# A change to a kernel

A Trainium2 kernel in raw Bass. Each change is traced through the code before it is run; then its result is given, and at the end why.

## The inputs

From the reference program:

~~~python
D_MODEL = 1024
BATCH = 1
SEQ = 2048
DEPTH = 1
DEC_BATCH = 8
DEC_SEQ = 1
PAST_LEN = 1024
PAGE_SIZE = 128
DN_HEADS = 4
DN_DK = 128
DN_DV = 128
CONV_W = 4
CHUNK = 64
AT_HEADS = 8
AT_HD = 64
DIL_PAIRS = ((128, 1), (512, 4), (2048, 16))
WIN_MAX = max(w for w, _ in DIL_PAIRS)
BAND_BLK = 128
NUM_BUCKETS = 32
MAX_DIST = 2048
FFN_HIDDEN = -(-8 * D_MODEL // (3 * 256)) * 256
PLE_DIM = 256
RMS_EPS = 1e-6
DN_QK = DN_HEADS * DN_DK
DN_V = DN_HEADS * DN_DV
CONV_CH = 2 * DN_QK + DN_V
AT_W = AT_HEADS * AT_HD
MIX_W = DN_V + AT_W
IN_SPLITS = (CONV_CH, CONV_CH + DN_V, CONV_CH + DN_V + DN_HEADS, CONV_CH + DN_V + 2 * DN_HEADS,
             CONV_CH + DN_V + 2 * DN_HEADS + AT_W, CONV_CH + DN_V + 2 * DN_HEADS + 2 * AT_W)
IN_COLS = CONV_CH + DN_V + 2 * DN_HEADS + 3 * AT_W
kernel_name = 'hybrid_gated_delta_dilated_swa_step'
~~~

The reference program's inputs, by name, type and shape:

~~~text
x_prompt: float32 [1, 2048, 1024]
x_sample: float32 [8, 1, 1024]
cache_conv: float32 [1, 8, 3, 1536]
state_delta: float32 [1, 8, 4, 128, 128]
cache_win_k: float32 [1, 8, 1024, 8, 64]
cache_win_v: float32 [1, 8, 1024, 8, 64]
p_prompt: float32 [1, 1, 2048, 256]
p_sample: float32 [1, 8, 1, 256]
rel_bias: float32 [32, 8]
g_pre_mix: float32 [1, 1024]
w_in: float32 [1, 1024, 3592]
conv_w: float32 [1, 4, 1536]
a_log: float32 [1, 4]
dt_bias: float32 [1, 4]
g_dn_out: float32 [1, 128]
w_out: float32 [1, 1024, 1024]
g_post_mix: float32 [1, 1024]
g_pre_ffn: float32 [1, 1024]
w_gate_up: float32 [1, 1024, 5632]
w_down: float32 [1, 2816, 1024]
g_post_ffn: float32 [1, 1024]
w_ple_proj: float32 [1, 256, 1024]
w_ple_gate: float32 [1, 1024, 1024]
g_ple: float32 [1, 1024]
~~~

## The kernel

This version passes the check below. Parts that the changes do not touch are left out, as marked.

~~~python
from contextlib import ExitStack
import numpy as np
import concourse.bass as bass
from concourse import mybir
F32 = mybir.dt.float32
F32R = mybir.dt.float32r
ALU = mybir.AluOpType
ACT = mybir.ActivationFunctionType
AX_X = mybir.AxisListType.X
P = 128
D = 1024
S = 2048
NSAMP = 8
TB = 412
NB = 5
TOK = NB * TB
KD = D // P
HEADS, DK = 4, 128
AH, HD = 8, 64
FF = 2816
KF = FF // P
PLE = 256
KP = PLE // P
EPS = 1e-6
BIG = 1e30
# ... lines 26 to 33 stand in the diff
        return ctx.enter_context(nc.psum_tensor(name, shape, dtype))
    def sem(name):
        semaphores.append(nc.alloc_semaphore(name))
        return semaphores[-1]
    def clear():
        nc.clear_and_free_semaphores(semaphores)
        nc.all_engine_barrier()
    ctx.callback(clear)
    return sbuf, psum, sem
# ... lines 43 to 57 left out
def norm_and_input_projection(nc, t):
    with ExitStack() as ctx:
        sbuf, psum, sem = allocators(nc, ctx)
# ... lines 61 to 63 left out
        w_raw = sbuf("pa_w", [P, 2, KD * P], F32)
        w_hi = sbuf("pa_whi", [P, 2, KD * P], F32R)
        w_lo = sbuf("pa_wlo", [P, 2, KD * P], F32R)
        rstd = sbuf("pa_rstd", [P, TOK], F32)
        gain = sbuf("pa_gain", [P, KD], F32)
        eps = sbuf("pa_eps", [P, 1], F32)
        ones_mean = sbuf("pa_ones", [P, P], F32)
# ... lines 71 to 76 left out
        squares_done = sem("pa_squares_done")
        adds_done = sem("pa_adds_done")
        halves_summed = sem("pa_halves_summed")
        roots_done = sem("pa_roots_done")
# ... lines 81 to 84 left out
        w_loaded = [sem(f"pa_w_loaded{par}") for par in range(2)]
        w_hi_done = sem("pa_w_hi_done")
        w_lo_done = sem("pa_w_lo_done")
# ... lines 88 to 115 left out
        def _(sp):
            def load_w(c, par):
                sp.dma_start(w_raw[:, par, :], t["w_in"][c]).then_inc(w_loaded[par], 16)
# ... lines 119 to 217 left out
        def _(act):
# ... lines 219 to 231 left out
            def square(u):
                act.wait_ge(h_lo_done, u + 1)
                act.activation(xh[u % RING], xh[u % RING], ACT.Square).then_inc(squares_done, 1)
            def root(b):
                act.wait_ge(halves_summed, 2 * b + 2)
                act.activation(rstd[:, block_cols(b)], ps[:, MEAN_BANK, 0:TB], ACT.Sqrt, bias=eps[:, 0:1]).then_inc(roots_done, 1)
# ... lines 238 to 284 left out
        def _(pe):
# ... lines 286 to 295 left out
            def products(b, bank, par, first=False):
                for k in range(KD):
# ... lines 298 to 300 left out
                    mm = hi_lo_products(pe, ps[:, bank, 0:TB], w_hi[:, par, w], w_lo[:, par, w],
# ... lines 302 to 328 left out
        def _(dve):
# ... lines 330 to 340 left out
            def invert(b):
                dve.wait_ge(roots_done, b + 1)
                dve.reciprocal(rstd[:, block_cols(b)], rstd[:, block_cols(b)]).then_inc(rstd_done, 1)
                dve.wait_ge(rstd_done, b + 1)
# ... lines 345 to 450 left out
def delta_and_attention(nc, t):
    with ExitStack() as ctx:
        sbuf, psum, sem = allocators(nc, ctx)
# ... lines 454 to 483 left out
        gain = sbuf("pb_gain", [P, 1], F32)
        qkv = [sbuf(f"pb_qkv{v}", [P, 2, 12 * P], F32) for v in range(len(DILS))]
        vtok = [sbuf(f"pb_vtok{v}", [P, 2, AH * HD], F32) for v in range(len(DILS))]
        bias = [sbuf(f"pb_bias{v}", [P, 2, AH * 2 * P], F32) for v in range(2)]
# ... lines 488 to 621 left out
        def _(pool):
# ... lines 623 to 640 left out
            def roots(c, n):
# ... lines 642 to 644 left out
                part = slice(4 * n, 4 * n + 4)
# ... lines 646 to 688 left out
        def _(act):
# ... lines 690 to 699 left out
            def square(c, n, first=False):
                if not first:
                    act.wait_ge(roots_done, 2 * (c - 1) + n + 1)
                act.wait_ge(kq_raw_turned, 2 * c + n + 1)
                for h in range(4 * n, 4 * n + 4):
                    m = act.activation(squares[:, h, :], col(bank(n), h % 4), ACT.Square, accum_out=ss[:, h:h + 1])
                m.then_inc(squared, 1)
# ... lines 707 to 718 left out
            def exponents(c, par, j):
                n = c * STEPS + j
                if c < NC:
# ... lines 722 to 725 left out
                    for i, h in enumerate(hs):
                        nm, dn = AH * HD + h, AH * HD + AH + h
                        m = act.activation(keys_seen(e[:, j % 2, :], j)[:, i, :], keys_seen(s[:, j % 2, :], j)[:, i, :], ACT.Exp,
                                           bias=uo[v][:, nm:nm + 1], accum_out=uo[v][:, dn:dn + 1])
                    m.then_inc(exp_done, 1)
            def slot(c, par, j):
# ... lines 732 to 796 left out
        def _(pe):
# ... lines 798 to 854 left out
            def slot(c, par, j):
# ... lines 856 to 999 left out
        def _(dve):
# ... lines 1001 to 1027 left out
            def slot(c, par, jj, j):
# ... lines 1029 to 1154 left out
def bias_rows(t, sbuf, ps, sem):
    NV = len(DILS)
# ... lines 1157 to 1161 left out
    loaded, ones_set, widened, summed, stored = named(sem, "pr_", "loaded ones_set widened summed stored")
    copied = sem("pr_copied")
    def load(sp):
        for half in ROW_HALVES:
# ... lines 1166 to 1175 left out
        for half in ROW_HALVES:
# ... lines 1177 to 1179 left out
        for half in ROW_HALVES:
            dve.tensor_copy(rel_wide[half, :, :],
                            rel[half, :].rearrange("p (h o) -> p h o", o=1).broadcast_to([33, AH, P])).then_inc(widened, 1)
    def pair(n):
# ... lines 1184 to 1205 left out
HB = HEADS * NSAMP
NBH = NSAMP * AH
# ... lines 1208 to 1211 left out
def samples(nc, t):
    with ExitStack() as ctx:
        sbuf, psum, sem = allocators(nc, ctx)
        NV = len(DILS)
# ... lines 1216 to 1223 left out
        eps = sbuf("sd_eps", [P, 1], F32)
# ... lines 1225 to 1230 left out
        gain = sbuf("sd_gain", [P, 1], F32)
        sq = sbuf("sd_sq", [P, 2 * HB], F32)
        root = sbuf("sd_root", [P, 2 * HB], F32)
# ... lines 1234 to 1248 left out
        bias = sbuf("sa_bias", [NBH, NV, P + 1], F32)
# ... lines 1250 to 1259 left out
        loaded, state_loaded, stored = named(sem, "sd_", "loaded state_loaded stored")
# ... lines 1261 to 1442 left out
        def _(dve):
# ... lines 1444 to 1491 left out
            for n in range(NV):
                dve.scalar_tensor_tensor(s[:, FIRST[n]:FIRST[n] + KEYS[n]], ps[0:NBH, 7, FIRST[n]:FIRST[n] + KEYS[n]],
                                         HD ** -0.5, bias[:, n, P - KEYS[n]:P], ALU.mult, ALU.add).then_inc(s_done, 1)
# ... lines 1495 to 1512 left out
            dve.reciprocal(den[:, :], den[:, :]).then_inc(recip_done, 1)
# ... lines 1514 to 1533 left out
            dve.reciprocal(oroot[:, :], oroot[:, :]).then_inc(o_recips, 1)
            dve.wait_ge(o_recips, 1)
            dve.scalar_tensor_tensor(o[:, :], o[:, :], gain[:, 0:1], oroot[:, :], ALU.mult, ALU.mult).then_inc(o_gained, 1)
# ... lines 1537 to 1552 left out
MIX_BLOCKS = ((0, 384), (384, 768), (768, 1152), (1152, 1536), (1536, 1792), (1792, TOK))
NMB = len(MIX_BLOCKS)
MW = 384
NTILE = S // P
USLOTS = 4
MIX_BANKS = 5
W_RING = 4
# ... lines 1560 to 1562 left out
        step(2 * j - 1, 1, False)
        step(2 * j, 0, False)
def wait_at_least(engine, semaphore, value):
    if not isinstance(value, int) or value > 0:
# ... lines 1567 to 1572 stand in the diff
        w_raw = sbuf("mc_w", [P, W_RING, KD * P], F32)
        heads = sbuf("mc_heads", [P, HEADS, MW], F32)
        mix_hi = sbuf("mc_mixhi", [P, 2, KD, MW], F32R)
        w_hi = sbuf("mc_whi", [P, KD, KD * P], F32R)
# ... lines 1577 to 1583 left out
        parts = sbuf("mc_parts", [P, NV, AH], F32)
# ... lines 1585 to 1589 left out
        prod_ps = psum("mc_prod", [P, MIX_BANKS, 512], F32)
        mean_ps = psum("mc_mean", [P, 512], F32)
        turn_ps = psum("mc_turn", [P, 2, 512], F32)
        gain = sbuf("mc_gain", [P, KD], F32)
        eps = sbuf("mc_eps", [P, 1], F32)
        ones_mean = sbuf("mc_ones", [P, P], F32)
# ... lines 1596 to 1601 stand in the diff
         total_done, recip_done, weights_done, scaled01, scaled2, summed01, merged, turned, turned_hi, turned_lo, w_hi_done, w_lo_done,
         heads_hi, heads_lo, samples_hi, samples_lo, prod_done, bank_read, sums_done, means_done, roots_done,
         recips_done, scaled_done, x1_done) = named(sem, "mc_", """const_loaded consts_set heads_loaded samples_loaded
            x_loaded stored max_steps w_ready w_exp parts_done total_done recip_done weights_done scaled01 scaled2 summed01 merged
            turned turned_hi turned_lo w_hi_done w_lo_done heads_hi heads_lo samples_hi samples_lo prod_done bank_read
            sums_done means_done roots_done recips_done scaled_done x1_done""")
        block = ctx.enter_context(nc.Block())
        LAST = NMB - 1
        ALONE = 5
        SAMPLE0 = S - MIX_BLOCKS[LAST][0]
        def width(b):
            return MIX_BLOCKS[b][1] - MIX_BLOCKS[b][0]
        def tiles(b):
            return range(MIX_BLOCKS[b][0] // P, min(MIX_BLOCKS[b][1], S) // P) if b < NMB else range(0)
# ... lines 1616 to 1635 left out
        def _(sp):
            def load_u(i):
                if i >= NTILE:
                    return
                if i >= USLOTS:
                    sp.wait_ge(turned, i - USLOTS + 1)
# ... lines 1642 to 1645 left out
            def load_w(j):
                if j >= W_RING:
                    sp.wait_ge(w_lo_done, j - W_RING + 1)
                sp.dma_start(w_raw[:, j % W_RING, :], t["w_out"][j]).then_inc(w_loaded[j % W_RING], 16)
            def load_heads(b):
                if b:
                    sp.wait_ge(heads_lo, b)
                sp.dma_start(heads[:, :, 0:width(b)],
                             t["mix"].rearrange("k p t -> p k t")[:, 0:HEADS, MIX_BLOCKS[b][0]:MIX_BLOCKS[b][1]]).then_inc(heads_loaded, 16)
            def load_x(b):
                if b:
                    sp.wait_ge(stored, 2 * 16 * b)
                for n, there, here in segments(b):
                    sp.dma_start(x[:, :, here], t["xT"][n][:, :, there]).then_inc(x_loaded, 16)
# ... lines 1660 to 1670 stand in the diff
                if i < 3:
                    load_w(i + 1)
            sp.dma_start(samples[:, :, :], t["mix"].rearrange("k p t -> p k t")[:, HEADS:2 * HEADS, S:TOK]).then_inc(samples_loaded, 16)
            for j in range(W_RING, KD):
                load_w(j)
# ... lines 1676 to 1678 left out
                    load_heads(1)
            load_x(0)
            for b in range(NMB):
# ... lines 1682 to 1687 stand in the diff
                    load_u(i)
                if b:
                    store_x1(b - 1, 1)
                    load_x(b)
                if b + 2 < NMB:
# ... lines 1693 to 1698 stand in the diff
        @block.gpsimd
        def _(pool):
            pool.memset(ones_mean[:, :], 1.0 / D).then_inc(consts_set, 1)
            pool.memset(eps[:, :], EPS).then_inc(consts_set, 1)
            def split_heads(b):
                pool.wait_ge(heads_hi, b + 1)
                pool.tensor_tensor(mix_lo[:, b % 2, 0:HEADS, 0:width(b)], heads[:, :, 0:width(b)],
                                   mix_hi[:, b % 2, 0:HEADS, 0:width(b)].bitcast(F32), ALU.subtract).then_inc(heads_lo, 1)
            def split_w(j):
                pool.wait_ge(w_hi_done, j + 1)
                pool.tensor_tensor(w_lo[:, j, :], w_raw[:, j % W_RING, :], w_hi[:, j, :].bitcast(F32), ALU.subtract).then_inc(w_lo_done, 1)
# ... lines 1710 to 1715 left out
            pool.wait_ge(w_lo_done, ALONE)
# ... lines 1717 to 1731 left out
        def _(act):
# ... lines 1733 to 1737 left out
            def take(i):
                par, cols = place(i)
                act.wait_ge(turned, i + 1)
                act.activation(mix_hi[:, par, HEADS:KD, cols], turn_ps[:, i % 2, :].rearrange("p (n s) -> p n s", n=HEADS),
                               ACT.Copy).then_inc(turned_hi, 1)
            def split_heads(b):
                act.wait_ge(heads_loaded, 16 * b + 16)
                if b >= 2:
                    act.wait_ge(prod_done, (b - 1) * KD)
                act.activation(mix_hi[:, b % 2, 0:HEADS, 0:width(b)], heads[:, :, 0:width(b)], ACT.Copy).then_inc(heads_hi, 1)
            def split_w(j):
                act.wait_ge(w_loaded[j % W_RING], 16 * (j // W_RING + 1))
                act.activation(w_hi[:, j, :], w_raw[:, j % W_RING, :], ACT.Copy).then_inc(w_hi_done, 1)
            def split_samples():
                act.wait_ge(samples_loaded, 16)
                act.wait_ge(prod_done, (LAST - 1) * KD)
                act.activation(mix_hi[:, LAST % 2, HEADS:KD, SAMPLE0:SAMPLE0 + PADS], samples[:, :, :], ACT.Copy).then_inc(samples_hi, 1)
            def evacuate(b, j):
                n = b * KD + j
                act.wait_ge(prod_done, n + 1)
                act.activation(out[b % 2][:, j, 0:width(b)], prod_ps[:, n % MIX_BANKS, 0:width(b)], ACT.Copy)
                if j >= 3:
                    act.wait_ge(sums_done, b * (KD - 1) + (j - 2))
                act.activation(sq[:, j % 2, 0:width(b)] if j else acc[:, 0:width(b)], prod_ps[:, n % MIX_BANKS, 0:width(b)],
                               ACT.Square).then_inc(bank_read, 1)
# ... lines 1763 to 1768 stand in the diff
            split_w(1)
            exponents(1)
            take(0)
# ... lines 1772 to 1781 left out
            for b in range(NMB):
                following = list(tiles(b + 1))
                if following:
                    exponents(following[0] + 2)
                if b:
                    root(b - 1)
                if b >= 2:
                    act.wait_ge(x1_done, 2 * b - 2)
                evacuate(b, 0)
                evacuate(b, 1)
                if 0 < b < LAST:
# ... lines 1793 to 1798 stand in the diff
                        if n:
                            exponents(following[n] + 2)
                    evacuate(b, 2 * n + 2)
# ... lines 1802 to 1807 stand in the diff
            pe.wait_ge(consts_set, 2)
            def turn(i):
                pe.wait_ge(merged, i + 1)
                if i >= 2:
                    pe.wait_ge(turned_lo, i - 1)
                for n in range(4):
                    m = pe.transpose(turn_ps[:, i % 2, n * P:(n + 1) * P], u[:, i % USLOTS, 0, n * P:(n + 1) * P], ident[:, :])
                m.then_inc(turned, 1)
            def mean(b):
                pe.wait_ge(sums_done, b * (KD - 1) + (KD - 1))
                pe.matmul(mean_ps[:, 0:width(b)], ones_mean[:, :], acc[:, 0:width(b)], start=True, stop=True).then_inc(means_done, 1)
            def products(b, j, first=0, last=KD):
                n = b * KD + j
                if b == 0 and first == 0:
                    pe.wait_ge(w_lo_done, j + 1)
                if n >= MIX_BANKS:
                    pe.wait_ge(bank_read, n - MIX_BANKS + 1)
                for k in range(first, last):
                    if j == 0 and k == 0:
                        pe.wait_ge(heads_lo, b + 1)
                    if j == 0 and k == HEADS:
                        pe.wait_ge(turned_lo, tiles(b).stop)
                        if b == LAST:
                            pe.wait_ge(samples_lo, 1)
                    w = slice(k * P, (k + 1) * P)
                    mm = hi_lo_products(pe, prod_ps[:, n % MIX_BANKS, 0:width(b)], w_hi[:, j, w], w_lo[:, j, w],
# ... lines 1834 to 1839 stand in the diff
                    if j == 0:
                        pe.wait_ge(const_loaded, 32)
                    turn(j)
# ... lines 1843 to 1852 left out
            for b in range(1, NMB):
                following = list(tiles(b + 1))
                for j in range(KD):
                    if j == 1:
                        mean(b - 1)
# ... lines 1858 to 1863 stand in the diff
            def maxima(i):
                return u[:, i % USLOTS, :, AH * HD:AH * HD + AH]
            def denominators(i):
                return u[:, i % USLOTS, :, AH * HD + AH:UROW]
            def weigh(i):
                if i >= NTILE:
# ... lines 1870 to 1883 left out
            def merge(i):
# ... lines 1885 to 1888 left out
                dve.tensor_tensor(parts[:, :, :], w, denominators(i), ALU.mult).then_inc(parts_done, 1)
# ... lines 1890 to 1892 left out
                dve.tensor_reduce(total[:, :], parts[:, :, :].rearrange("p v h -> p h v"), AX_X, ALU.add).then_inc(total_done, 1)
                dve.wait_ge(total_done, i + 1)
                dve.reciprocal(total[:, :], total[:, :]).then_inc(recip_done, 1)
# ... lines 1896 to 1909 left out
            def low(i):
                par, cols = place(i)
                dve.wait_ge(turned_hi, i + 1)
                dve.tensor_tensor(mix_lo[:, par, HEADS:KD, cols], turn_ps[:, i % 2, :].rearrange("p (n s) -> p n s", n=HEADS),
                                  mix_hi[:, par, HEADS:KD, cols].bitcast(F32), ALU.subtract).then_inc(turned_lo, 1)
# ... lines 1915 to 1919 left out
            def invert(b):
                dve.wait_ge(roots_done, b + 1)
                dve.reciprocal(rstd[:, 0:width(b)], ssum[:, 0:width(b)]).then_inc(recips_done, 1)
                dve.wait_ge(recips_done, b + 1)
# ... lines 1924 to 1934 left out
            def low_heads():
                dve.wait_ge(heads_hi, 1)
                dve.tensor_tensor(mix_lo[:, 0, 0:HEADS, :], heads[:, :, :], mix_hi[:, 0, 0:HEADS, :].bitcast(F32),
                                  ALU.subtract).then_inc(heads_lo, 1)
            def merge_and_weigh(i):
                if i < NTILE:
                    merge(i)
                weigh(i + 1)
# ... lines 1943 to 1948 stand in the diff
            merge_and_weigh(0)
            split_w(1)
            merge_and_weigh(1)
# ... lines 1952 to 1960 left out
            for b in range(NMB):
                following = list(tiles(b + 1))
# ... lines 1963 to 1980 left out
                for i in following[2:]:
                    merge_and_weigh(i + 1)
                for i in following[1:2]:
# ... lines 1984 to 1998 stand in the diff
PAIRS = 3
FIRST_TOKENS = ((0, TH), (2 * TH, 3 * TH), (4 * TH, TOK - TH))
OVERLAP = 5 * TH - (TOK - TH)
KEPT = 16
NG = PAIRS * KF
L11, L12, L22, L21 = range(4)
S1, S2, S3, S4 = range(4, 8)
W_PIECES = (L11, S1, S2, L12, S3, S4, L22)
W_SUM_ORDER = (S1, S3, S2, S4)
# ... lines 2008 to 2022 stand in the diff
        x_hi = sbuf("gu_xhi", [P, NPC, KD // 2, TH], F32R)
        x_lo = sbuf("gu_xlo", [P, NPC, KD // 2, TH], F32R)
        p1, p5, u2, u3, u4 = (sbuf("gu_" + n, [P, 2, TH], F32) for n in "p1 p5 u2 u3 u4".split())
        row = sbuf("gu_row", [P, 2, 2 * TH], F32)
        rstd = sbuf("gu_rstd", [P, 2, TH], F32)
        gain = sbuf("gu_gain", [P, KD], F32)
        eps = sbuf("gu_eps", [P, 1], F32)
        ones_mean = sbuf("gu_ones", [P, P], F32)
        ps = psum("gu_ps", [P, 8, 512], F32)
# ... lines 2032 to 2048 stand in the diff
        prod_done = sem("gu_prod_done")
        p1_copied, p5_copied, u2_done, c11_done, u3_done, u4_done, c22_done, c12_done, c21_done = named(
            sem, "gu_", "p1_copied p5_copied u2_done c11_done u3_done u4_done c22_done c12_done c21_done")
# ... lines 2052 to 2055 left out
        block = ctx.enter_context(nc.Block())
        def bank(i):
            return ps[:, i, 0:TH]
        MEAN = bank(NPC)
        def w_piece(part, par):
            return w_raw[:, par, part, :] if part < 4 else w_sum[:, part - 4, :]
# ... lines 2062 to 2073 left out
        def add_squares(engine, p, n):
            if n < 2:
                engine.wait_ge(squares_done, 4 * p + 2 * n + 2)
                into, of = parts[:, 4 + n, :, :], parts[:, 6 + n, :, :]
            else:
                engine.wait_ge(squares_added, 4 * (p - 1) + n)
                m = 4 - n
                into, of = parts[:, 4:6, 0:m, :], parts[:, 4:6, m:2 * m, :]
# ... lines 2082 to 2091 stand in the diff
                        first = FIRST_TOKENS[p][blk]
                        sp.dma_start(parts[:, 2 * half + blk, :, :],
                                     t["x1"][:, half * (KD // 2):(half + 1) * (KD // 2), first:first + TH]).then_inc(x_loaded, 16)
            def load_w(g, j, par):
                src = t["w_gate_up"][j] if isinstance(j, int) else t["w_gate_up"][bass.ds(j, 1)].rearrange("o p w -> p (o w)")
                sp.dma_start(w_raw[:, par, :, :].rearrange("p q w -> p (q w)"), src).then_inc(w_loaded[par], 16)
            def store(g, j, par, p):
                row_of = t["a"][j:j + 1] if isinstance(j, int) else t["a"][bass.ds(j, 1)]
                for blk in range(2):
                    sp.wait_ge(acts_done, 2 * g + blk + 1)
                    skip = OVERLAP if blk and p == PAIRS - 1 else 0
# ... lines 2103 to 2113 stand in the diff
                sp.dma_start(t[new][n:n + 1, 0:PAST - 1], t[old][n:n + 1, 1:PAST]).then_inc(shifted, 16)
            for g in range((PAIRS - 1) * KF):
                p, j = divmod(g, KF)
                sp.wait_ge(w_lo_done, NPC * (g + 1))
                load_w(g + 2, (g + 2) % KF, g % 2)
                if j == 1:
                    sp.wait_ge(x_lo_done, NPC * (p + 1))
# ... lines 2121 to 2127 left out
            for j in range(KF - 2):
                g = g0 + j
                sp.wait_ge(w_lo_done, NPC * (g + 1))
                load_w(g + 2, j + 2, g % 2)
                if j == 2:
                    sp.wait_ge(x_lo_done, NPC * PAIRS)
                    sp.dma_start(kept[:, :, :], t["a"].rearrange("k p t -> p k t")[:, 0:KEPT, 0:TB]).then_inc(kept_loaded, 16)
                    sp.dma_start(down_w[:, :, :].rearrange("p h w -> p (h w)"), t["w_down"][0]).then_inc(kept_loaded, 16)
# ... lines 2136 to 2142 left out
        def _(pool):
            pool.memset(ones_mean[:, :], 1.0 / D).then_inc(consts_set, 1)
            pool.memset(eps[:, :], EPS).then_inc(consts_set, 1)
            def low(g, i, par):
                pool.wait_ge(w_hi_done, NPC * g + i + 1)
                pool.tensor_tensor(w_lo[:, i, :], w_piece(W_PIECES[i], par), w_hi[:, i, :].bitcast(F32),
                                   ALU.subtract).then_inc(w_lo_done, 1)
# ... lines 2150 to 2157 left out
            for i in range(NPC):
# ... lines 2159 to 2161 left out
        def _(act):
            act.wait_ge(consts_set, 2)
            def high(g, i, par, first=False):
                part = W_PIECES[i]
                if part < 4:
                    act.wait_ge(w_loaded[par], 16 if first else (g - par) * 8 + 16)
                else:
                    act.wait_ge(w_sums_done, 4 * g + W_SUM_ORDER.index(part) + 1)
                act.activation(w_hi[:, i, :], w_piece(part, par), ACT.Copy).then_inc(w_hi_done, 1)
# ... lines 2171 to 2179 stand in the diff
                act.wait_ge(means_done, 2 * p + blk + 1)
                act.activation(rstd[:, blk, :], MEAN, ACT.Sqrt, bias=eps[:, 0:1]).then_inc(roots_done, 1)
            def high_x(p, i):
                part = X_PIECES[i]
# ... lines 2184 to 2190 stand in the diff
            def work(g, par, place):
                for i in range(NPC):
                    act.wait_ge(prod_done, NPC * g + i + 1)
# ... lines 2194 to 2198 left out
                    if not last_group(g):
                        high(g + 1, i, 1 - par)
                    if at(place, KF - 1):
                        high_x(place[0] + 1, i)
# ... lines 2203 to 2208 left out
                if place is not None:
                    p, j = place
                    if j in (2, 3, 4, 5):
# ... lines 2212 to 2243 stand in the diff
                pe.matmul(MEAN, ones_mean[:, :], parts[:, 4 + blk, 0, :], start=True, stop=True).then_inc(means_done, 1)
            bank_taken = (p1_copied, p5_copied, u2_done, c11_done, u3_done, c12_done, c21_done)
            def product(g, i):
                pe.wait_ge(w_lo_done, NPC * g + i + 1)
                for k in range(KD // 2):
                    w = slice(k * P, (k + 1) * P)
                    mm = hi_lo_products(pe, bank(i), w_hi[:, i, w], w_lo[:, i, w], x_hi[:, i, k, :], x_lo[:, i, k, :],
                                        k == 0, k == KD // 2 - 1)
                mm.then_inc(prod_done, 1)
            def work(g, par, place):
                for i in range(NPC):
                    wait_at_least(pe, bank_taken[i], g)
                    if place is None or place[1] == 0:
                        pe.wait_ge(x_lo_done, NPC * (PAIRS - 1 if place is None else place[0]) + i + 1)
# ... lines 2258 to 2265 stand in the diff
            dve.wait_ge(gain_loaded, 16)
            def invert(p, blk):
                dve.wait_ge(roots_done, 2 * p + blk + 1)
                dve.reciprocal(rstd[:, blk, :], rstd[:, blk, :]).then_inc(recips_done, 1)
            def norm(p, k):
                if k == 0:
                    dve.wait_ge(recips_done, 2 * p + 2)
                slots, kk = slice(k // (KD // 2) * 2, k // (KD // 2) * 2 + 2), k % (KD // 2)
                dve.scalar_tensor_tensor(parts[:, slots, kk, :], parts[:, slots, kk, :], gain[:, k:k + 1], rstd[:, :, :],
                                         ALU.mult, ALU.mult).then_inc(normed, 1)
            def x_sum(p, n):
                out, of, less = ((T1, R12, R11), (T3, R22, R12), (T2, R22, T1), (T4, R21, T2))[n]
                if n == 0:
                    dve.wait_ge(normed, KD * (p + 1))
                elif n >= 2:
                    dve.wait_ge(x_sums_done, 4 * p + (1 if n == 2 else 3))
                dve.tensor_tensor(parts[:, out, :, :], parts[:, of, :, :], parts[:, less, :, :], ALU.subtract).then_inc(x_sums_done, 1)
            def low_x(p, i):
                dve.wait_ge(x_hi_done, NPC * p + i + 1)
                dve.tensor_tensor(x_lo[:, i, :, :], parts[:, X_PIECES[i], :, :], x_hi[:, i, :, :].bitcast(F32),
                                  ALU.subtract).then_inc(x_lo_done, 1)
            def w_sums(g, par, first=False):
                dve.wait_ge(w_loaded[par], 16 if first else (g - par) * 8 + 16)
                wait_at_least(dve, w_lo_done, NPC * g - 1)
# ... lines 2290 to 2296 left out
            def finish(g, par):
                dve.wait_ge(prod_done, NPC * (g + 1))
# ... lines 2299 to 2302 left out
                dve.tensor_tensor(row[:, par, 0:TH], u3[:, par, :], p1[:, par, :], ALU.mult).then_inc(acts_done, 1)
                dve.wait_ge(gates_done, 2 * g + 2)
                dve.tensor_tensor(row[:, par, TH:2 * TH], p5[:, par, :], u4[:, par, :], ALU.mult).then_inc(acts_done, 1)
            def add_sixth(g, par):
                dve.wait_ge(prod_done, NPC * g + 3)
# ... lines 2308 to 2312 left out
            def add_second(g, par):
                dve.wait_ge(prod_done, NPC * g + 4)
                dve.tensor_tensor(p1[:, par, :], bank(3), p1[:, par, :], ALU.add).then_inc(c11_done, 1)
            def add_seventh(g, par):
                dve.wait_ge(prod_done, NPC * g + 5)
# ... lines 2318 to 2320 left out
            def add_third(g, par):
                dve.wait_ge(prod_done, NPC * g + 6)
                dve.wait_ge(u4_done, g + 1)
                dve.tensor_tensor(u4[:, par, :], bank(5), u4[:, par, :], ALU.add).then_inc(c12_done, 1)
            def work(g, par, place):
# ... lines 2326 to 2336 left out
                if turn:
                    low_x(place[0] + 1, 2)
                    low_x(place[0] + 1, 3)
                add_seventh(g, par)
                if turn:
                    low_x(place[0] + 1, 4)
                    low_x(place[0] + 1, 5)
                add_third(g, par)
                if turn:
                    low_x(place[0] + 1, 6)
                if place is not None:
                    p, j = place
                    if j in (12, 13):
                        invert(p + 1, j - 12)
                    if j in (13, 14, 15, 16):
                        norm(p + 1, 2 * (j - 13))
                        norm(p + 1, 2 * (j - 13) + 1)
# ... lines 2354 to 2387 stand in the diff
            low_x(0, 6)
            groups(dve, work)
            finish(NG - 1, 1)
    return kept, down_w
A_PARTS = (0, 4, 10, KEPT, KF)
def down_projection_and_embedding_gate(nc, t, kept, w_raw, kept_scope):
    with ExitStack() as ctx:
        down_scope = ExitStack()
        def down(name, shape, dtype=F32):
            return down_scope.enter_context(nc.sbuf_tensor(name, shape, dtype))
        w_hi = down("pe_whi", [P, 4, KH * P], F32R)
        a_hi = down("pe_ahi", [P, KF, TB], F32R)
        w_lo = down("pe_wlo", [P, 4, KH * P], F32R)
# ... lines 2401 to 2407 left out
        rstd = down("pe_rstd", [P, TB])
# ... lines 2409 to 2411 left out
        sbuf, psum, sem = allocators(nc, ctx)
# ... lines 2413 to 2433 left out
        gain = sbuf("pe_gain", [P, KD], F32)
        ggain = sbuf("pf_gain", [P, KD], F32)
        eps = sbuf("pe_eps", [P, 1], F32)
        ones_mean = sbuf("pe_ones", [P, P], F32)
# ... lines 2438 to 2449 left out
        w_loaded = (sem("pe_w_loaded0"), sem("pe_w_loaded1"))
        w_hi_done = sem("pe_w_hi_done")
        w_lo_done = sem("pe_w_lo_done")
        w_half_read = sem("pe_w_half_read")
        x_loaded = sem("pe_x_loaded")
        prod_done = sem("pe_prod_done")
        bank_read = sem("pe_bank_read")
        sums_done = sem("pe_sums_done")
        means_done = sem("pe_means_done")
        roots_done = sem("pe_roots_done")
        recips_done = sem("pe_recips_done")
        scaled_done = sem("pe_scaled_done")
        x2_done = sem("pe_x2_done")
        stored = sem("pe_stored")
# ... lines 2464 to 2482 left out
        squares_done = sem("pf_squares_done")
# ... lines 2484 to 2495 left out
        LAST = NB - 1
# ... lines 2497 to 2499 left out
        def _(sp):
            sp.dma_start(gain[:, :], t["g_post_ffn"]).then_inc(gain_loaded, 16)
            sp.dma_start(ggain[:, :], t["g_ple"]).then_inc(ggain_loaded, 16)
            def load_w(n, half, j):
                wait_at_least(sp, w_lo_done, 2 * n + (half - 1))
                sp.dma_start(w_raw[:, half, :], t["w_down"][j][:, half * KH * P:(half + 1) * KH * P]
                             ).then_inc(w_loaded[half], 16)
# ... lines 2507 to 2615 left out
        def _(act):
# ... lines 2617 to 2643 left out
            def root(b):
                act.wait_ge(means_done, b + 1)
                act.activation(ssum[:, :], mean_ps[:, 0:TB], ACT.Sqrt, bias=eps[:, 0:1]).then_inc(roots_done, 1)
# ... lines 2647 to 2693 left out
            def square(b, par, j):
                act.wait_ge(gated_done, b * KD + (j + 1))
                if j >= 3:
                    act.wait_ge(gsums_done, b * (KD - 1) + (j - 2))
                act.activation(gsq[:, j % 2, :] if j else gacc[:, :], gated[par][:, j, :], ACT.Square).then_inc(squares_done, 1)
# ... lines 2699 to 2729 left out
        def _(pe):
# ... lines 2731 to 2734 left out
            def block_products(b):
                for j in range(KD):
                    wait_at_least(pe, bank_read, b * KD + (j - 3))
                    for k in range(KF):
# ... lines 2739 to 2746 left out
                        mm = hi_lo_products(pe, prod_ps[:, j % 4, 0:TB], w_hi[:, q, w], w_lo[:, q, w],
# ... lines 2748 to 2760 left out
            def project(b, j, first):
# ... lines 2762 to 2764 left out
                for k in range(KP):
                    w = slice(k * P, (k + 1) * P)
                    mm = hi_lo_products(pe, prod_ps[:, j % 4, 0:TB], wp_hi[:, j, w], wp_lo[:, j, w],
                                        p_hi[:, k, :], p_lo[:, k, :], k == 0, k == KP - 1)
                mm.then_inc(proj_done, 1)
            def gate_products(b, par, first):
# ... lines 2771 to 2777 left out
                for j in range(KD):
# ... lines 2779 to 2785 left out
                    for k in range(KD):
# ... lines 2787 to 2789 left out
                        mm = hi_lo_products(pe, gate_ps[:, j % 2, 0:TB], wg_hi[:, j, w], wg_lo[:, j, w],
# ... lines 2791 to 2797 left out
        def _(dve):
# ... lines 2799 to 2803 left out
            def split_a(b):
                for g in range(KH):
                    if g == FIRST_PAIRS and isinstance(b, int) and b == 0:
                        split_w(1)
                    pair = slice(2 * g, 2 * g + 2)
# ... lines 2809 to 2816 left out
            def invert(b):
                dve.wait_ge(roots_done, b + 1)
                dve.reciprocal(rstd[:, :], ssum[:, :]).then_inc(recips_done, 1)
                dve.wait_ge(recips_done, b + 1)
# ... lines 2821 to 2859 left out
            def add_gate_square(b, j):
                dve.wait_ge(squares_done, b * KD + (j + 1))
# ... lines 2862 to 2864 left out
            def gate_invert(b):
                dve.wait_ge(groots_done, b + 1)
                dve.reciprocal(grstd[:, :], gssum[:, :]).then_inc(grecips_done, 1)
# ... lines 2868 to 2914 left out
def wait_for_caches(nc, shifted):
    with nc.Block() as block:
        @block.sync
        def _(sp):
            sp.wait_ge(shifted, 16 * 2 * NSAMP)
SCRATCH = {"dn": (12, P, S), "dn_samp": (12, P, NSAMP), "z": (4, P, TOK), "at4": (12, P, S), "at16": (12, P, S),
           "ba": (36, TOK), "bias_flat": (len(DILS), FLAT), "U": (len(DILS), S, UROW), "gates": (NC, HEADS * P), "mix": (KD, P, TOK),
           "x1": (P, KD, TOK), "a": (KF, P, TOK), "x2": (NB, P, KD, TB)}
# ... lines 2923 to 2925 left out
def build(nc, t):
    for name, shape in SCRATCH.items():
        t[name] = nc.dram_tensor("scratch_" + name, list(shape), F32, kind="Internal").ap()
    with nc.semaphore("caches_shifted") as shifted:
        norm_and_input_projection(nc, t)
# ... lines 2931 to 2938 stand in the diff
    return np.ascontiguousarray(w.reshape(k, P, n, P).transpose(2, 1, 0, 3)).reshape(n, P, k * P)
def columns_of(g, k):
    return np.ascontiguousarray(g.reshape(k, P).T)
# ... lines 2942 to 3004 left out
~~~

## The check

Each version is built for the chip and then run in the instruction-level simulator with its race detector on. The run must end, and the outputs must be finite and agree with the reference within bounds. A version can fail by a data race, a semaphore race, a deadlock, NaN or inf, wrong values, a read of memory that it has not written, or a refusal by the build. The simulator fills memory that was never written with NaN and refuses most reads of bytes that still belong to an earlier tile.

## Change 1, to the kernel above

~~~diff
--- before.py
+++ after.py
@@ -26,8 +26,8 @@
 DILS = (1, 4, 16)
 UROW = AH * HD + 2 * AH
 PAST = 1024
-def allocators(nc, ctx):
-    semaphores = []
+def allocators(nc, ctx, inherited=()):
+    semaphores = list(inherited)
     def sbuf(name, shape, dtype):
         return ctx.enter_context(nc.sbuf_tensor(name, shape, dtype))
     def psum(name, shape, dtype):
@@ -1567,6 +1567,8 @@
         engine.wait_ge(semaphore, value)
 def merge_and_project(nc, t):
     with ExitStack() as ctx:
+        with nc.sbuf_tensor("gu_parts", [P, 8, KD // 2, TH], F32) as pair, nc.sbuf_tensor("gu_w", [P, 2, 4, HQ], F32) as gate_w:
+            pass
         sbuf, psum, sem = allocators(nc, ctx)
         NV = len(DILS)
         u = sbuf("mc_u", [P, USLOTS, NV, UROW], F32)
@@ -1596,6 +1598,12 @@
         acc = sbuf("mc_acc", [P, MW], F32)
         ssum = sbuf("mc_ssum", [P, MW], F32)
         rstd = sbuf("mc_rstd", [P, MW], F32)
+        pair_gain = sbuf("mc_pair_gain", [P, KD], F32)
+        pair_rstd = sbuf("mc_pair_rstd", [P, 2, TH], F32)
+        pair_loaded = [sem(f"mc_pair_loaded{slot}") for slot in range(4)]
+        pair_gain_loaded = sem("mc_pair_gain_loaded")
+        pair_squares, pair_means, pair_roots, pair_recips, pair_normed, gate_w_loaded = (
+            nc.alloc_semaphore("gu_" + n) for n in "squares_done means_done roots_done recips_done normed w_loaded0".split())
         u_loaded = [sem(f"mc_u_loaded{s}") for s in range(USLOTS)]
         w_loaded = [sem(f"mc_w_loaded{s}") for s in range(W_RING)]
         (const_loaded, consts_set, heads_loaded, samples_loaded, x_loaded, stored, max_steps, w_ready, w_exp, parts_done,
@@ -1660,11 +1668,23 @@
             def store_x1(b, n):
                 sp.wait_ge(x1_done, 2 * b + n + 1)
                 sp.dma_start(t["x1"][:, half(n), MIX_BLOCKS[b][0]:MIX_BLOCKS[b][1]], x[:, half(n), 0:width(b)]).then_inc(stored, 16)
+            def load_pair():
+                sp.wait_ge(turned, NTILE)
+                sp.wait_ge(stored, 2 * 16 * 2)
+                for slot in (0, 2, 1, 3):
+                    half, first = slot // 2, FIRST_TOKENS[0][slot % 2]
+                    sp.dma_start(pair[:, slot, :, :],
+                                 t["x1"][:, half * (KD // 2):(half + 1) * (KD // 2), first:first + TH]).then_inc(pair_loaded[slot], 16)
+            def load_gate_w():
+                sp.wait_ge(prod_done, LAST * KD)
+                sp.wait_ge(heads_lo, NMB)
+                sp.dma_start(gate_w[:, 0, :, :].rearrange("p q w -> p (q w)"), t["w_gate_up"][0]).then_inc(gate_w_loaded, 16)
             load_w(0)
             load_heads(0)
             load_u(0)
             sp.dma_start(ident[:, :], t["consts"][:, 0:P]).then_inc(const_loaded, 16)
             sp.dma_start(gain[:, :], t["g_post_mix"]).then_inc(const_loaded, 16)
+            sp.dma_start(pair_gain[:, :], t["g_pre_ffn"]).then_inc(pair_gain_loaded, 16)
             load_w(1)
             for i in range(1, 4):
                 load_u(i)
@@ -1682,6 +1702,8 @@
                 following = [i + USLOTS for i in tiles(b + 1)]
                 for i in following[:1]:
                     load_u(i)
+                if b == LAST:
+                    load_gate_w()
                 if b:
                     store_x1(b - 1, 0)
                 for i in following[1:2]:
@@ -1693,6 +1715,8 @@
                     load_heads(b + 2)
                 for i in following[2:]:
                     load_u(i)
+                if b == LAST - 1:
+                    load_pair()
             for n in range(2):
                 store_x1(LAST, n)
             sp.wait_ge(stored, 2 * 16 * NMB)
@@ -1763,6 +1787,15 @@
             def root(b):
                 act.wait_ge(means_done, b + 1)
                 act.activation(ssum[:, 0:width(b)], mean_ps[:, 0:width(b)], ACT.Sqrt, bias=eps[:, 0:1]).then_inc(roots_done, 1)
+            def square_pair(n):
+                slot = 2 * (n % 2) + n // 2
+                act.wait_ge(pair_loaded[slot], 16)
+                act.wait_ge(w_lo_done, KD)
+                act.wait_ge(heads_lo, NMB)
+                act.activation(pair[:, 4 + slot, :, :], pair[:, slot, :, :], ACT.Square).then_inc(pair_squares, 1)
+            def root_pair(blk):
+                act.wait_ge(pair_means, blk + 1)
+                act.activation(pair_rstd[:, blk, :], turn_ps[:, blk, 0:TH], ACT.Sqrt, bias=eps[:, 0:1]).then_inc(pair_roots, 1)
             split_w(0)
             split_heads(0)
             exponents(0)
@@ -1793,6 +1826,9 @@
                     split_heads(b + 1)
                 if b == LAST - 1:
                     split_samples()
+                if b == LAST:
+                    square_pair(2)
+                    square_pair(3)
                 for n in range(3):
                     if n < len(following):
                         take(following[n])
@@ -1802,6 +1838,11 @@
                     evacuate(b, 2 * n + 3)
                     if b == 0 and n == 0:
                         split_heads(1)
+                    if b == LAST and n < 2:
+                        root_pair(n)
+                if b == LAST - 1:
+                    square_pair(0)
+                    square_pair(1)
             root(LAST)
         @block.tensor
         def _(pe):
@@ -1834,6 +1875,14 @@
                                         mix_hi[:, b % 2, k, 0:width(b)], mix_lo[:, b % 2, k, 0:width(b)], k == 0, k == KD - 1)
                 if last == KD:
                     mm.then_inc(prod_done, 1)
+            def mean_pair(blk):
+                pe.wait_ge(turned_lo, NTILE)
+                for half in range(2):
+                    pe.wait_ge(pair_squares, 2 * blk + half + 1)
+                    for k in range(KD // 2):
+                        mm = pe.matmul(turn_ps[:, blk, 0:TH], ones_mean[:, :], pair[:, 4 + 2 * half + blk, k, :],
+                                       start=half == 0 and k == 0, stop=half == 1 and k == KD // 2 - 1)
+                mm.then_inc(pair_means, 1)
             for j in range(MIX_BANKS - 1):
                 products(0, j, 0, HEADS)
                 if j < 3:
@@ -1858,6 +1907,8 @@
                     if j in (2, 4, 6) and j // 2 <= len(following):
                         turn(following[j // 2 - 1])
                     products(b, j)
+                    if b == LAST and j in (2, 4):
+                        mean_pair(j // 2 - 1)
             mean(LAST)
         @block.vector
         def _(dve):
@@ -1943,6 +1994,17 @@
             def split_w(j):
                 dve.wait_ge(w_hi_done, j + 1)
                 dve.tensor_tensor(w_lo[:, j, :], w_raw[:, j % W_RING, :], w_hi[:, j, :].bitcast(F32), ALU.subtract).then_inc(w_lo_done, 1)
+            def invert_pair(blk):
+                dve.wait_ge(pair_roots, blk + 1)
+                dve.reciprocal(pair_rstd[:, blk, :], pair_rstd[:, blk, :]).then_inc(pair_recips, 1)
+            def norm_pair(half):
+                dve.wait_ge(pair_gain_loaded, 16)
+                dve.wait_ge(pair_recips, 1)
+                for kk in range(KD // 2):
+                    k = half * (KD // 2) + kk
+                    m = dve.scalar_tensor_tensor(pair[:, 2 * half, kk, :], pair[:, 2 * half, kk, :], pair_gain[:, k:k + 1],
+                                                 pair_rstd[:, 0, :], ALU.mult, ALU.mult)
+                m.then_inc(pair_normed, 2)
             split_w(0)
             low_heads()
             weigh(0)
@@ -1984,15 +2046,23 @@
                     low(i)
                 if b:
                     add_x(b - 1, 1)
+                if b == LAST:
+                    invert_pair(0)
                 add_square(b, 5)
+                if b == LAST:
+                    norm_pair(0)
                 add_square(b, 6)
                 for i in following[2:]:
                     low(i)
+                if b == LAST:
+                    norm_pair(1)
                 add_square(b, 7)
+            invert_pair(1)
             invert(LAST)
             for n in range(2):
                 scale(LAST, n)
                 add_x(LAST, n)
+    return pair, gate_w, pair_rstd, (pair_squares, pair_means, pair_roots, pair_recips, pair_normed, gate_w_loaded)
 KH = KF // 2
 HQ = KD // 2 * P
 TH = 344
@@ -2008,15 +2078,14 @@
 R11, R12, R21, R22, T1, T2, T3, T4 = range(8)
 X_PIECES = (R11, T1, T2, R21, T3, R22, T4)
 NPC = len(W_PIECES)
-def gate_and_up(nc, t, shifted, kept_scope):
+def gate_and_up(nc, t, shifted, kept_scope, first):
     with ExitStack() as ctx:
-        with nc.sbuf_tensor("gu_parts", [P, 8, KD // 2, TH], F32) as parts:
-            pass
+        parts, w_raw, first_rstd, inherited = first
+        squares_done, means_done, roots_done, recips_done, normed, w_loaded0 = inherited
         kept = kept_scope.enter_context(nc.sbuf_tensor("kept", [P, KEPT, TB], F32))
         down_w = kept_scope.enter_context(nc.sbuf_tensor("down_w", [P, 2, KH * P], F32))
-        sbuf, psum, sem = allocators(nc, ctx)
-        sbuf("gu_to_w", [P, 8 * (KD // 2) * TH - KEPT * TB - 2 * KH * P], F32)
-        w_raw = sbuf("gu_w", [P, 2, 4, HQ], F32)
+        sbuf, psum, sem = allocators(nc, ctx, inherited)
+        sbuf("gu_to_w", [P, 8 * (KD // 2) * TH - KEPT * TB - 2 * KH * P + 2 * 4 * HQ], F32)
         w_sum = sbuf("gu_wsum", [P, 4, HQ], F32)
         w_hi = sbuf("gu_whi", [P, NPC, HQ], F32R)
         w_lo = sbuf("gu_wlo", [P, NPC, HQ], F32R)
@@ -2032,17 +2101,11 @@
         gain_loaded = sem("gu_gain_loaded")
         consts_set = sem("gu_consts_set")
         x_loaded = sem("gu_x_loaded")
-        first_loaded = [sem(f"gu_first_loaded{slot}") for slot in range(4)]
-        squares_done = sem("gu_squares_done")
         squares_added = sem("gu_squares_added")
-        means_done = sem("gu_means_done")
-        roots_done = sem("gu_roots_done")
-        recips_done = sem("gu_recips_done")
-        normed = sem("gu_normed")
         x_sums_done = sem("gu_x_sums_done")
         x_hi_done = sem("gu_x_hi_done")
         x_lo_done = sem("gu_x_lo_done")
-        w_loaded = (sem("gu_w_loaded0"), sem("gu_w_loaded1"))
+        w_loaded = (w_loaded0, sem("gu_w_loaded1"))
         w_sums_done = sem("gu_w_sums_done")
         w_hi_done = sem("gu_w_hi_done")
         w_lo_done = sem("gu_w_lo_done")
@@ -2082,10 +2145,6 @@
             engine.tensor_tensor(into, into, of, ALU.add).then_inc(squares_added, 1)
         @block.sync
         def _(sp):
-            def load_first(slot):
-                half, first = slot // 2, FIRST_TOKENS[0][slot % 2]
-                sp.dma_start(parts[:, slot, :, :],
-                             t["x1"][:, half * (KD // 2):(half + 1) * (KD // 2), first:first + TH]).then_inc(first_loaded[slot], 16)
             def load_x(p):
                 for half in range(2):
                     for blk in range(2):
@@ -2103,11 +2162,6 @@
                     first = FIRST_TOKENS[p][blk]
                     sp.dma_start(row_of[:, :, first + skip:first + TH], row[:, par, blk * TH + skip:(blk + 1) * TH]).then_inc(a_stored[par], 16)
             sp.dma_start(gain[:, :], t["g_pre_ffn"]).then_inc(gain_loaded, 16)
-            load_first(0)
-            load_first(2)
-            load_w(0, 0, 0)
-            load_first(1)
-            load_first(3)
             load_w(1, 1, 1)
             caches = (("new_cache_k", "cache_k"), ("new_cache_v", "cache_v"))
             def shift(new, old, n):
@@ -2171,9 +2225,7 @@
             def square(p, n):
                 half, blk = n % 2, n // 2
                 slot = 2 * half + blk
-                if p == 0:
-                    act.wait_ge(first_loaded[slot], 16)
-                elif n == 0:
+                if n == 0:
                     act.wait_ge(x_loaded, 64 * p)
                 act.activation(parts[:, 4 + slot, :, :], parts[:, slot, :, :], ACT.Square).then_inc(squares_done, 1)
             def root(p, blk):
@@ -2184,7 +2236,7 @@
                 if p:
                     act.wait_ge(x_sums_done, 4 * (p + 1))
                 elif part < T1:
-                    act.wait_ge(normed, {R11: 2, R22: 6, R21: 8}[part])
+                    act.wait_ge(normed, {R11: 2, R21: 4, R22: 8}[part])
                 else:
                     act.wait_ge(x_sums_done, part - T1 + 1)
                 act.activation(x_hi[:, i, :, :], parts[:, part, :, :], ACT.Copy).then_inc(x_hi_done, 1)
@@ -2212,32 +2264,18 @@
                         square(p + 1, j - 2)
                     if j in (10, 11):
                         root(p + 1, j - 10)
-            square(0, 0)
-            square(0, 1)
-            for i in range(3):
+            high_x(0, 0)
+            for i in range(NPC):
                 high(0, i, 0, True)
-            root(0, 0)
-            square(0, 2)
-            square(0, 3)
-            high(0, 3, 0, True)
-            root(0, 1)
-            for i in range(4, NPC):
-                high(0, i, 0, True)
+                if i == 0:
+                    high_x(0, 3)
             for i in range(NPC):
-                high_x(0, i)
+                if i not in (0, 3):
+                    high_x(0, i)
             groups(act, work)
         @block.tensor
         def _(pe):
             pe.wait_ge(consts_set, 2)
-            def first_mean(blk):
-                if blk:
-                    pe.wait_ge(roots_done, blk)
-                for half in range(2):
-                    pe.wait_ge(squares_done, 2 * blk + half + 1)
-                    for k in range(KD // 2):
-                        mm = pe.matmul(MEAN, ones_mean[:, :], parts[:, 4 + 2 * half + blk, k, :],
-                                       start=half == 0 and k == 0, stop=half == 1 and k == KD // 2 - 1)
-                mm.then_inc(means_done, 1)
             def mean(p, blk):
                 pe.wait_ge(squares_added, 4 * p)
                 wait_at_least(pe, roots_done, 2 * p + blk)
@@ -2258,8 +2296,6 @@
                     product(g, i)
                 if place is not None and place[1] in (10, 11):
                     mean(place[0] + 1, place[1] - 10)
-            for blk in range(2):
-                first_mean(blk)
             groups(pe, work)
         @block.vector
         def _(dve):
@@ -2354,34 +2390,29 @@
                     if j in (17, 18):
                         x_sum(p + 1, 2 * (j - 17))
                         x_sum(p + 1, 2 * (j - 17) + 1)
-            def first_norm(slot):
-                half, blk = divmod(slot, 2)
-                dve.wait_ge(recips_done, blk + 1)
+            def first_norm(half):
+                dve.wait_ge(recips_done, 2)
                 for kk in range(KD // 2):
                     k = half * (KD // 2) + kk
-                    m = dve.scalar_tensor_tensor(parts[:, slot, kk, :], parts[:, slot, kk, :], gain[:, k:k + 1], rstd[:, blk, :],
-                                                 ALU.mult, ALU.mult)
+                    m = dve.scalar_tensor_tensor(parts[:, 2 * half + 1, kk, :], parts[:, 2 * half + 1, kk, :], gain[:, k:k + 1],
+                                                 first_rstd[:, 1, :], ALU.mult, ALU.mult)
                 m.then_inc(normed, 2)
             def first_x_sum(n):
                 out, of, less = ((T1, R12, R11), (T2, R22, T1), (T3, R22, R12), (T4, R21, T2))[n]
-                dve.wait_ge(normed, (4, 6, 6, 8)[n])
+                dve.wait_ge(normed, (6, 8, 8, 8)[n])
                 if n in (1, 3):
                     dve.wait_ge(x_sums_done, (0, 1, 0, 2)[n])
                 dve.tensor_tensor(parts[:, out, :, :], parts[:, of, :, :], parts[:, less, :, :], ALU.subtract).then_inc(x_sums_done, 1)
             w_sums(0, 0, True)
-            invert(0, 0)
-            first_norm(R11)
-            invert(0, 1)
             low_x(0, 0)
-            first_norm(R12)
+            first_norm(0)
             first_x_sum(0)
-            first_norm(R22)
             low_x(0, 1)
+            first_norm(1)
             first_x_sum(1)
-            first_norm(R21)
             low_x(0, 2)
+            low_x(0, 3)
             first_x_sum(2)
-            low_x(0, 3)
             low_x(0, 4)
             first_x_sum(3)
             low_x(0, 5)
@@ -2931,8 +2962,8 @@
         samples(nc, t)
         delta_and_attention(nc, t)
         kept_scope = ExitStack()
-        merge_and_project(nc, t)
-        kept, down_w = gate_and_up(nc, t, shifted, kept_scope)
+        first = merge_and_project(nc, t)
+        kept, down_w = gate_and_up(nc, t, shifted, kept_scope, first)
         down_projection_and_embedding_gate(nc, t, kept, down_w, kept_scope)
         wait_for_caches(nc, shifted)
 def tiles_of(w, k, n):
~~~

### Trace

1. Hunks in order.
- `allocators`: takes `inherited` semaphores into the clear list.
- `merge_and_project` head: `pair` (gu_parts) and `gate_w` (gu_w) take addresses and are released at once.
- New `pair_gain`, `pair_rstd`, `pair_loaded[4]`, and six `gu_` semaphores outside the mc list.
- SP: `load_pair`, `load_gate_w`, the pair gain load, and their two call places.
- ACT: `square_pair`, `root_pair`. PE: `mean_pair` into `turn_ps`. DVE: `invert_pair`, `norm_pair`.
- `gate_and_up`: inherits buffers and semaphores, filler grows by `2 * 4 * HQ`, first loads, squares, means and roots removed.
- ACT order of `high_x(0, i)` changed, thresholds on `normed` changed. DVE start: `first_norm(half)`, new `first_x_sum` thresholds.
- `build`: passes `first`.

2. Addresses, bytes per partition. `pair` is 8*4*344*4 = 44032, slots of 5504. `gate_w` is 16384, at 44032..60416. In mc: `u` 0..25344, `w_raw` ..41728, `heads` ..47872, `mix_hi` ..72448 (parity 0 ends at 60160). In gate: kept 26368 + down_w 11264 + filler 5696*4 = 22784 gives 60416, so `w_sum` starts exactly after `gate_w`. The layouts agree.

3. Does `load_pair` overwrite live `u`? Slots 0..3 cover 0..22016. It waits `turned` 16; `turn(15)` waits `merged` 16, and `load_u` already uses `turned` as the release of a slot. Is x1 stored? Tokens 0..688 lie in blocks 0 and 1. SP has passed `load_x(4)`, which waits `stored` 128, the sum of all eight stores issued by then, so the wait for 64 is met only with every store landed. Closed.

4. Do the squares overwrite `w_raw` or `heads`? Slots 4..7 cover 22016..44032. `square_pair` waits `w_lo_done` 8 and `heads_lo` 6, the full totals. The tail of `u` is covered by `pair_loaded`, whose DMA was issued after the wait on `turned`. Closed.

5. `load_gate_w` writes 44032..52224: the tail of `heads`, and parity 0 of `mix_hi`. `prod_done` 40 ends block 4, the last user of parity 0; `heads_lo` 6 ends `heads`. Its semaphore is not in the mc clear list, so a late landing is still counted for the gate's `wait_ge(w_loaded[par], 16)`. Closed.

6. PSUM. `mean_pair` writes `turn_ps` bank `blk`, 344 columns, after `turned_lo` 16; `low(15)` waited `turned_hi` 16, so ACT and DVE reads of both banks are finished. `root_pair(0)` reads one bank while `mean_pair(1)` writes the other. Closed.

7. Can the new waits block? Block 4: SP waits `turned` 16, given by PE at b=4, j=4, which needs nothing SP issues later. ACT squares 0 and 1 after `evacuate(4, 7)`. Block 5: ACT squares 2 and 3 after `evacuate(5, 1)`; PE means follow j=2 and j=4; `root_pair(0)` follows `evacuate(5, 3)`, `root_pair(1)` follows `evacuate(5, 5)`, which needs `sums_done` 38, the third add of the block and before `invert_pair(0)`. `evacuate(5, 7)` needs 40, `add_square(5, 5)`, right after `invert_pair(0)`, which needs only `root_pair(0)`. No cycle.

8. Values carried over: squares 4, means 2, roots 2, recips 2, normed 4. `norm_pair` scales slots 0 (R11) and 2 (R21) with `pair_rstd[:, 0]`, after `pair_recips` 1. The gate's `square`, `root` and `invert` for p = 1 count from 4, 2 and 2 as before.

9. `pair_rstd` survives into the gate as `first_rstd`. Gate tiles: `w_sum` to 68608, `w_hi` 82944, `w_lo` 97280, `x_hi` 135808, `x_lo` 174336, five work tiles 188096, `row` 193600, `rstd` 196352, then gain, eps and `ones_mean` to about 196.9 thousand. Whether `pair_rstd` lies above depends on mc tiles partly left out, so the exact address and the mc total cannot be formed; `pair_rstd` comes after large visible tiles plus at least mix_lo, w_lo, x and two out tiles used in the code, which put it above 200000 if their shapes match their uses. No overlap shows.

10. Gate, DVE thresholds. `first_norm(0)` scales slot 1 (R12), `normed` 6; `first_norm(1)` slot 3 (R22), 8. T1 = R12 - R11 waits 6, T2 = R22 - T1 waits 8 and one sum, T3 waits 8, T4 waits 8 and two sums. ACT: R11 at 2, R21 at 4, R22 at 8. All agree with the writers.

11. Gate, ACT order. The printed code is
`high_x(0, 0)`, then `for i in range(NPC): high(0, i, 0, True)` with `if i == 0: high_x(0, 3)`, then `if i not in (0, 3): high_x(0, i)`.
Each call ends with `.then_inc(x_hi_done, 1)`. So the count goes: piece 0 gives 1, piece 3 gives 2, piece 1 gives 3, piece 2 gives 4, piece 4 gives 5, piece 5 gives 6, piece 6 gives 7. Does the reader know this order? `low_x` is unchanged:
`dve.wait_ge(x_hi_done, NPC * p + i + 1)`.
For p = 0:
- `low_x(0, 0)` waits 1: piece 0 written. Good.
- `low_x(0, 1)` waits 2: met by piece 3. It reads `x_hi[:, 1, :, :]`, written only by the increment that makes 3.
- `low_x(0, 2)` waits 3: met by piece 1, while it reads piece 2, which makes 4.
- `low_x(0, 3)` waits 4: pieces 0, 3, 1, 2 done. Good, and 4, 5, 6 agree as well.

12. Does anything else order ACT's write of piece 1 before the DVE read? DVE waits before `low_x(0, 1)`: `w_loaded`, `recips_done` 2, `normed` 6, and its own sums. None comes from ACT after piece 3. In the other direction, `high_x(0, 1)` waits `x_sums_done` 1, raised just before `low_x(0, 1)`, so the write may start only near the time of the read. ACT also has `high(0, 1)` to `high(0, 6)` in front of it. The two accesses to bytes 102784..108288 have no edge on any schedule. `low_x(0, 2)` has the same gap over piece 2.

13. Could this show first as something else? The semaphore has one incrementing engine, in order, so it is not a semaphore race. The DVE may meet bytes left by mc tiles or never written under that name, which would be the stale-read form; that depends on whether ACT has landed its write, and timing is close: ACT has seven weight copies and piece 3 ahead of it, DVE has `w_sums`, `low_x(0, 0)`, four scalings and one sum. The missing order exists either way.

14. Remaining places: PE waits `x_lo_done`, raised by DVE in order 0..6, so its counting holds for `x_lo`, but the low half of pieces 1 and 2 is computed from unordered data. The mc additions close in steps 3 to 8. The certain fault is the unordered read of `x_hi` pieces 1 and 2 against ACT's writes, so a data race is forecast, with a stale read as the less likely first report.

Verdict before the run: it fails with a data race (chance of passing: 4 in 100).

### Result

The version failed with a data race.

~~~text
RaceCondition: Single-core race (core 0)
READ(gu_parts) without proper synchronization with prior op WRITE(gu_parts) which is DVE instruction #1530, but this READ is only synchronized with DVE instructions through #1529.
Prior Instruction I-25558 : DVE TensorTensor wait:S[gu_normed]>=6 out=[dt.float32@gu_parts_set+5504:[[11008, 128], [1, 1376]]] in=[dt.float32@gu_parts_set+1376:[[11008, 128], [1, 1376]], dt.float32@gu_parts_set:[[11008, 128], [1, 1376]]] op=AluOpType.subtract  update:S[gu_x_sums_done]++1
Current Instruction I-25560 : DVE TensorTensor wait:S[gu_x_hi_done]>=2 out=[dt.float32r@gu_xlo_set+1376:[[9632, 128], [1, 1376]]] in=[dt.float32@gu_parts_set+5504:[[11008, 128], [1, 1376]], dt.float32@gu_xhi_set+1376:[[9632, 128], [1, 1376]]] op=AluOpType.subtract  update:S[gu_x_lo_done]++1
~~~

## Trying a fix

Step 11 found it. The message's `S[gu_x_hi_done]>=2` is `low_x(0, 1)`, released by piece 3; it reports T1, because count 2 also fails to carry `first_x_sum(0)`'s write through `high_x(0, 1)`. Counts must follow ACT's order 0, 3, 1, 2, 4, 5, 6; this mends piece 2 too.

~~~diff
--- before.py
+++ after.py
@@ -2318,5 +2318,5 @@
                 dve.tensor_tensor(parts[:, out, :, :], parts[:, of, :, :], parts[:, less, :, :], ALU.subtract).then_inc(x_sums_done, 1)
             def low_x(p, i):
-                dve.wait_ge(x_hi_done, NPC * p + i + 1)
+                dve.wait_ge(x_hi_done, NPC * p + i + 1 if p else (1, 3, 4, 2, 5, 6, 7)[i])
                 dve.tensor_tensor(x_lo[:, i, :, :], parts[:, X_PIECES[i], :, :], x_hi[:, i, :, :].bitcast(F32),
                                   ALU.subtract).then_inc(x_lo_done, 1)
~~~

Count 3 now stands for piece 1 and count 4 for piece 2, and their ACT copies waited for sums 1 and 2, which DVE issues before the matching `low_x`. So both inputs are ordered and no cycle appears. Later pairs keep their counts, and `x_lo_done` keeps its order. The risk is a fault further on in the handed-over buffers, such as an overlap of `first_rstd` with a gate tile, that this race hid. Chance of passing: 88 in 100.

The patched version passed the check.

The pass confirms that the new counts order both copied pieces and the sums behind them, and that no other fault that the check finds was hidden; it was not run on a chip. The patch cures the fault and gives up nothing of the change. "Counts must follow ACT's order" is too strong: restoring `high_x` to 0 to 6 under the old counts would mend it too. Count 2 for piece 3 adds no wait after count 4.

## Why change 1 failed

The deciding rule is that one Vector instruction's completion is not ordered before the next one's read without a wait or an explicit drain; the message shows it for this pair, and the Trainium skill's VectorE page measured stale reads with no semaphore and no instruction between. Before the change, piece i gave count i + 1, so the wait was met only by a copy that had itself waited for its sum.

The skill also treats the engines as independent. By the code, DVE may subtract an `x_hi` piece 1 that ACT has not written, with six weight copies queued between. A chip could be harmed (not run).

The trace in hindsight. The forecast was right; step 11 decided it by recounting `x_hi_done`. The pair it named, `x_hi` piece 1 between ACT and DVE, has the same cause but is not the reported one, which is T1 in `gu_parts` between two DVE instructions.

Step 12's "its own sums" is false if it means `x_sums_done`: before `low_x(0, 1)` DVE waits on no `x_sums_done`, since `first_x_sum` waits it only for `n in (1, 3)`. Its list also omits `gain_loaded` 16 and the `x_hi_done` 1 of `low_x(0, 0)`. A DVE wait on `x_sums_done` 1 there would have ordered the reported pair.

Step 13's "timing is close" is a guess. Step 9 rested on left-out tiles. The patched version's pass settles both the step 9 doubt and the mc additions, for the checker only. Step 12's second gap, piece 2, is closed there by count 4.

To carry over. When calls that increment one counting semaphore are reordered, recheck every wait that takes count i + 1 to mean piece i, including same-engine Vector reads whose only order ran through another engine's increment.
